# A change to a kernel

A Trainium2 kernel in Tile. Each change is traced through the code before it is run; then its result is given, and at the end why.

## The reference

~~~python
import jax, jax.numpy as jnp
from jax import lax
import numpy as np
D_MODEL = 1024
BATCH = 1
SEQ = 2048
DEPTH = 1
DEC_BATCH = 8
DEC_SEQ = 1
PAST_LEN = 512
PAGE_SIZE = 128
D_MIX = D_MODEL
D_ATT = D_MIX // 2
D_CHK = D_MIX - D_ATT
HEAD_DIM = 64
N_HEADS = D_ATT // HEAD_DIM
CHUNK = 128
CH_GROUP = 128
N_GROUPS = D_CHK // CH_GROUP
Q_BLOCK = 128
EPS = 1e-6
SCALE = HEAD_DIM ** -0.5
SPLIT_IDX = (D_ATT, 2 * D_ATT, 3 * D_ATT, 3 * D_ATT + N_HEADS, 4 * D_ATT + N_HEADS,
             4 * D_ATT + N_HEADS + D_CHK, 4 * D_ATT + N_HEADS + 2 * D_CHK)
D_IN = 4 * D_ATT + N_HEADS + 3 * D_CHK
kernel_name = 'hymba_fox_chunk_gmlp_decode_step'
def rms_norm(x, g):
    xf = x.astype(jnp.float32)
    y = xf * lax.rsqrt(jnp.mean(xf * xf, axis=-1, keepdims=True) + EPS)
    return (y * g.astype(jnp.float32)).astype(x.dtype)
def branch_inputs(x, g_norm, w_in, b_f, g_q, g_k, g_v):
    B, S, _ = x.shape
    h = rms_norm(x, g_norm)
    p = h @ w_in
    q, k, v, fz, za, u, gv, zc = jnp.split(p, SPLIT_IDX, axis=-1)
    q = rms_norm(q.reshape(B, S, N_HEADS, HEAD_DIM), g_q)
    k = rms_norm(k.reshape(B, S, N_HEADS, HEAD_DIM), g_k)
    v = v.reshape(B, S, N_HEADS, HEAD_DIM)
    logf = jax.nn.log_sigmoid((fz + b_f).astype(jnp.float32))
    u = u.reshape(B, S, N_GROUPS, CH_GROUP)
    gv = rms_norm(gv.reshape(B, S, N_GROUPS, CH_GROUP), g_v.reshape(N_GROUPS, CH_GROUP))
    return q, k, v, logf, za, u, gv, zc
def fox_prompt(q, k, v, logf):
    f32 = jnp.float32
    B, S, H, Dh = q.shape
    c = jnp.cumsum(logf, axis=1).transpose(0, 2, 1)
    kf = k.astype(f32)
    vf = v.astype(f32)
    qf = q.astype(f32)
    pos_k = jnp.arange(S)
    def block(i):
        start = i * Q_BLOCK
        qb = lax.dynamic_slice_in_dim(qf, start, Q_BLOCK, axis=1)
        cb = lax.dynamic_slice_in_dim(c, start, Q_BLOCK, axis=2)
        s = jnp.einsum('bqhd,bkhd->bhqk', qb, kf) * SCALE
        s = s + cb[:, :, :, None] - c[:, :, None, :]
        pos_q = start + jnp.arange(Q_BLOCK)
        s = jnp.where(pos_k[None, :] <= pos_q[:, None], s, -jnp.inf)
        pr = jax.nn.softmax(s, axis=-1)
        return jnp.einsum('bhqk,bkhd->bqhd', pr, vf)
    o = lax.map(block, jnp.arange(S // Q_BLOCK))
    return o.transpose(1, 0, 2, 3, 4).reshape(B, S, H, Dh)
def fox_sample(q, k, v, logf, k_past, v_past, logf_past):
    f32 = jnp.float32
    P = k_past.shape[1]
    T = q.shape[1]
    kk = jnp.concatenate([k_past.astype(f32), k.astype(f32)], axis=1)
    vv = jnp.concatenate([v_past.astype(f32), v.astype(f32)], axis=1)
    c = jnp.cumsum(jnp.concatenate([logf_past.astype(f32), logf], axis=1), axis=1).transpose(0, 2, 1)
    s = jnp.einsum('bqhd,bkhd->bhqk', q.astype(f32), kk) * SCALE
    s = s + c[:, :, P:, None] - c[:, :, None, :]
    mask = jnp.arange(P + T)[None, :] <= (P + jnp.arange(T))[:, None]
    s = jnp.where(mask, s, -jnp.inf)
    pr = jax.nn.softmax(s, axis=-1)
    return jnp.einsum('bhqk,bkhd->bqhd', pr, vv)
def chunk_mix(gv, w_s, b_s):
    B, S, G, C = gv.shape
    n = -(-S // CHUNK)
    vp = jnp.pad(gv, ((0, 0), (0, n * CHUNK - S), (0, 0), (0, 0))).reshape(B, n, CHUNK, G, C)
    w = w_s * jnp.tril(jnp.ones((CHUNK, CHUNK), w_s.dtype))
    s = jnp.einsum('gts,bnsgc->bntgc', w, vp) + b_s.T[None, None, :, :, None]
    return s.reshape(B, n * CHUNK, G, C)[:, :S]
def merge(x, attn, za, mix, u, zc, w_out):
    B, S, _ = x.shape
    a = attn.astype(x.dtype).reshape(B, S, D_ATT) * jax.nn.silu(za)
    m = (u * mix.astype(x.dtype)).reshape(B, S, D_CHK) * jax.nn.silu(zc)
    return x + jnp.concatenate([a, m], axis=-1) @ w_out
def setup_inputs(seed: int = 0) -> dict:
    key = jax.random.key(seed)
    ks = jax.random.split(key, 16)
    f32 = jnp.float32
    n_pages = PAST_LEN // PAGE_SIZE
    n_used = DEC_BATCH * n_pages
    n_phys = n_used + (n_used + 3) // 4
    nrm = jax.random.normal
    x_prompt = nrm(ks[0], (BATCH, SEQ, D_MODEL), f32)
    x_sample = nrm(ks[1], (DEC_BATCH, DEC_SEQ, D_MODEL), f32)
    cache_k = nrm(ks[2], (DEPTH, n_phys, PAGE_SIZE, N_HEADS, HEAD_DIM), f32)
    cache_v = nrm(ks[3], (DEPTH, n_phys, PAGE_SIZE, N_HEADS, HEAD_DIM), f32)
    cache_logf = jax.nn.log_sigmoid(3.0 + nrm(ks[4], (DEPTH, n_phys, PAGE_SIZE, N_HEADS), f32))
    page_table = jax.random.permutation(ks[5], n_phys)[:n_used].reshape(DEC_BATCH, n_pages).astype(jnp.int32)
    g_norm = 1.0 + 0.02 * nrm(ks[6], (DEPTH, D_MODEL), f32)
    w_in = nrm(ks[7], (DEPTH, D_MODEL, D_IN), f32) * D_MODEL ** -0.5
    b_f = 3.0 + 0.5 * nrm(ks[8], (DEPTH, N_HEADS), f32)
    g_q = 1.0 + 0.02 * nrm(ks[9], (DEPTH, HEAD_DIM), f32)
    g_k = 1.0 + 0.02 * nrm(ks[10], (DEPTH, HEAD_DIM), f32)
    g_v = 1.0 + 0.02 * nrm(ks[11], (DEPTH, D_CHK), f32)
    w_s = nrm(ks[12], (DEPTH, N_GROUPS, CHUNK, CHUNK), f32) * CHUNK ** -0.5
    b_s = 1.0 + 0.1 * nrm(ks[13], (DEPTH, N_GROUPS, CHUNK), f32)
    w_out = nrm(ks[14], (DEPTH, D_MIX, D_MODEL), f32) * D_MIX ** -0.5
    return {'x_prompt': x_prompt, 'x_sample': x_sample, 'cache_k': cache_k, 'cache_v': cache_v,
            'cache_logf': cache_logf, 'page_table': page_table, 'g_norm': g_norm, 'w_in': w_in,
            'b_f': b_f, 'g_q': g_q, 'g_k': g_k, 'g_v': g_v, 'w_s': w_s, 'b_s': b_s, 'w_out': w_out}
def reference(x_prompt, x_sample, cache_k, cache_v, cache_logf, page_table, g_norm, w_in,
              b_f, g_q, g_k, g_v, w_s, b_s, w_out):
    DB = x_sample.shape[0]
    P = page_table.shape[1] * PAGE_SIZE
    xp, xs = x_prompt, x_sample
    kp_l, vp_l, lp_l, ks_l, vs_l, ls_l, gs_l = [], [], [], [], [], [], []
    for l in range(DEPTH):
        q, k, v, logf, za, u, gv, zc = branch_inputs(xp, g_norm[l], w_in[l], b_f[l], g_q[l], g_k[l], g_v[l])
        attn = fox_prompt(q, k, v, logf)
        mix = chunk_mix(gv, w_s[l], b_s[l])
        xp = merge(xp, attn, za, mix, u, zc, w_out[l])
        kp_l.append(k); vp_l.append(v); lp_l.append(logf)
        q2, k2, v2, logf2, za2, u2, gv2, zc2 = branch_inputs(xs, g_norm[l], w_in[l], b_f[l], g_q[l], g_k[l], g_v[l])
        k_past = cache_k[l][page_table].reshape(DB, P, N_HEADS, HEAD_DIM)
        v_past = cache_v[l][page_table].reshape(DB, P, N_HEADS, HEAD_DIM)
        logf_past = cache_logf[l][page_table].reshape(DB, P, N_HEADS)
        attn2 = fox_sample(q2, k2, v2, logf2, k_past, v_past, logf_past)
        mix2 = chunk_mix(gv2, w_s[l], b_s[l])
        xs = merge(xs, attn2, za2, mix2, u2, zc2, w_out[l])
        ks_l.append(k2); vs_l.append(v2); ls_l.append(logf2); gs_l.append(gv2)
    k_prompt = jnp.stack(kp_l); v_prompt = jnp.stack(vp_l); logf_prompt = jnp.stack(lp_l)
    k_sample = jnp.stack(ks_l); v_sample = jnp.stack(vs_l); logf_sample = jnp.stack(ls_l)
    gv_sample = jnp.stack(gs_l)
    return (xp, xs, k_prompt, v_prompt, logf_prompt, k_sample, v_sample, logf_sample, gv_sample)
_drawn_inputs = setup_inputs
def setup_inputs(seed=0):
    import zlib
    import numpy as np
    out = dict(_drawn_inputs(seed))
    spreads = {}
    factors = {'cache_logf': 3.08, 'g_norm': 2.721, 'g_q': 25.047, 'g_v': 7.463}
    for name, (base, spread) in spreads.items():
        noise = np.random.default_rng([zlib.crc32(name.encode()), seed]).standard_normal(out[name].shape)
        drawn = base * np.exp(spread * noise) if base else spread * noise
        out[name] = __import__('jax').numpy.asarray(drawn.astype(out[name].dtype))
    for name, factor in factors.items():
        out[name] = (out[name] * factor).astype(out[name].dtype)
    return out
~~~

## The kernel

This version passes the check below. Parts that the changes do not touch are left out, as marked.

~~~python
from contextlib import ExitStack
from itertools import chain
import concourse.bass as bass
import concourse.tile as tile
from concourse import bass_utils, mybir
from concourse.masks import make_identity
from concourse._compat import with_exitstack
F32 = mybir.dt.float32
F32R = mybir.dt.float32r
BF16 = mybir.dt.bfloat16
I32 = mybir.dt.int32
AF = mybir.ActivationFunctionType
ALU = mybir.AluOpType
AX = mybir.AxisListType
PSUM = bass.MemoryType.PSUM
DRAM = bass.MemoryType.DRAM
P = 128
SEQ = 2048
D = 1024
KT = D // P
NT = SEQ // P
NH = 8
HD = 64
NG = 4
EPS = 1e-6
SCALE = HD ** -0.5
BIG = 1e30
DB = 8
NPG = 4
D_IN = 3592
OQ, OK, OV, OF = 0, 512, 1024, 1536
OZA, OU, OGV, OZC = 1544, 2056, 2568, 3080
NCP = 2
FILL = 0.38
FILL7 = 0.38
LAG = 5600.0
AVLAG = 3
NPAIR = 5
WK = 10
FGAP = 1800.0
NSC = 2
NTP = 3
NAV = 2
KB0 = (0, 4, 12, 24)
QCS = (0, 1, 2, 3)
POOLSUM = (0, 1, 2, 3)
AHEAD = 0.6
QLEAD = 4
PRE = 1.2
DEC = (3300, 10000, 8000, 28000)
DSTART = 2
OAHEAD = 2
KORDER = (4, 5, 6, 7, 0, 1, 2, 3)
WOENG = ('act',)
OFIRST = 1
PAIRS = (14,)
KSTART = 8
NBET = 2
GLAG = 2500.0
RLAG = 2500.0
LAG2 = [0.0] * 14 + [1500.0, 6000.0]
TLAG = 1300.0
TLAG0 = 1300.0
ACLAG = 4000.0
@with_exitstack
def hymba_step(ctx, tc, x_prompt, x_sample, cache_k, cache_v, cache_logf, page_table, g_norm, w_in,
               b_f, g_q, g_k, g_v, w_s, b_s, w_out,
               y_prompt, y_sample, k_prompt, v_prompt, logf_prompt,
               k_sample, v_sample, logf_sample, gv_sample):
    nc = tc.nc
    n_phys = cache_k.shape[1]
    x = x_prompt[0]
    xs = x_sample.rearrange("b s d -> (b s) d")
    w = w_in[0]
    wo = w_out[0]
    y = y_prompt[0]
    ys = y_sample.rearrange("b s d -> (b s) d")
    k_out = k_prompt[0, 0].rearrange("s h d -> s (h d)")
    v_out = v_prompt[0, 0].rearrange("s h d -> s (h d)")
    lf_out = logf_prompt[0, 0]
    ks_out = k_sample[0].rearrange("b s h d -> (b s) (h d)")
    vs_out = v_sample[0].rearrange("b s h d -> (b s) (h d)")
    lfs_out = logf_sample[0].rearrange("b s h -> (b s) h")
    gvs_out = gv_sample[0].rearrange("b s g c -> (b s) (g c)")
    ck = cache_k[0].rearrange("n p h d -> n p (h d)")
    cv = cache_v[0].rearrange("n p h d -> n p (h d)")
    clf = cache_logf[0]
    const = ctx.enter_context(tc.tile_pool(name="const", bufs=1))
    big = ctx.enter_context(tc.tile_pool(name="big", bufs=16))
    med = ctx.enter_context(tc.tile_pool(name="med", bufs=11))
    wk = ctx.enter_context(tc.tile_pool(name="wk", bufs=WK))
    sm = ctx.enter_context(tc.tile_pool(name="sm", bufs=12))
    dr = ctx.enter_context(tc.tile_pool(name="dr", bufs=1, space=DRAM))
    cnt = [0]
    def tname(t):
        cnt[0] += 1
        return f"{t}_{cnt[0]}"
    def s8(dt=F32, t="s8"):
        return big.tile([P, 2048], dt, tag="s8", name=tname(t))
    def s4(dt=F32, t="s4"):
        return med.tile([P, D], dt, tag="s4", name=tname(t))
    def raw2():
        return med.tile([P, 512], F32, tag="raw", bufs=3, name=tname("raw"))
    def s2(dt=F32, t="s2"):
        return wk.tile([P, 512], dt, tag="t2", name=tname(t))
    def small(n):
        return sm.tile([P, 8], F32, tag="sm", name=tname("sm"))[:, :n]
    pool_of = {}
    def bank(tag, n=512):
        pool, bufs = pool_of[tag]
        return pool.tile([P, n], F32, tag=tag, bufs=bufs, name=tname(tag))
    class Pe:
        clock = 0.0
        waiting = []
        given = 0
        decode, steps = 1e12, None
    def pe(ns):
        Pe.clock += ns
    def later(ns, fn):
        Pe.given += 1
        Pe.waiting.append((Pe.clock + ns, Pe.given, fn))
        Pe.waiting.sort(key=lambda w_: w_[:2])
    def pump(all_=False):
        while Pe.waiting and (all_ or Pe.waiting[0][0] <= Pe.clock):
            Pe.waiting.pop(0)[2]()
        if not all_ and Pe.clock >= Pe.decode:
            Pe.decode = Pe.clock + (next(Pe.steps, None) or 1e12)
    def mm(out, lhsT, rhs, start, stop, ns):
        nc.tensor.matmul(out, lhsT, rhs, start=start, stop=stop)
        pe(ns)
    def transpose(out, in_, idn):
        nc.tensor.transpose(out, in_, idn)
        pe(109)
    ctx.enter_context(tc.manual_schedule(engines={mybir.EngineType.PE}))
    zero1 = const.tile([P, 1], F32, name="zero1")
    nc.vector.memset(zero1, 0.0)
    nc.scalar.activation(sm.tile([P, 8], F32, tag="sm", name="junk0")[:, :1], zero1, AF.Square, bias=zero1)
    ident = const.tile([P, P], F32, name="ident")
    make_identity(nc, ident)
    identb = const.tile([P, P], BF16, name="identb")
    nc.vector.tensor_copy(identb, ident)
    maskf = s2(t="maskf")[:, :P]
    nc.gpsimd.memset(maskf, 0.0)
    nc.gpsimd.affine_select(maskf, maskf, pattern=[[-1, P]], compare_op=ALU.is_ge, fill=BIG,
                            base=0, channel_multiplier=1)
    maskb = const.tile([P, 2, P], BF16, name="maskb")
    nc.vector.tensor_copy(maskb[:, 0], maskf)
    maskg = s2(t="maskg")[:, :P]
    nc.gpsimd.memset(maskg, 0.0)
    nc.gpsimd.affine_select(maskg, maskg, pattern=[[1, P]], compare_op=ALU.is_ge, fill=BIG,
                            base=0, channel_multiplier=-1)
    nc.vector.tensor_copy(maskb[:, 1], maskg)
    mhalf = const.tile([P, 8], F32, name="mhalf")
    nc.gpsimd.memset(mhalf, -0.5)
    pt_sb = const.tile([1, DB * NPG], I32, name="pt_sb")
    gT = const.tile([P, KT], F32, name="gT")
    nc.scalar.dma_start(gT, g_norm[0].rearrange("(k p) -> p k", p=P), allow_slow_non_contiguous=True)
    gqk = const.tile([P, 2, HD], F32, name="gqk")
    bfb = const.tile([P, NH], F32, name="bfb")
    gvT = const.tile([P, NG], F32, name="gvT")
    bsb = const.tile([P, NG, P], F32, name="bsb")
    w00 = const.tile([DB, NG], F32, name="w00")
    fz_all = const.tile([P, NT, NH], F32, name="fz_all")
    last = const.tile([NH, 4], F32, name="last")
    kbias = const.tile([P, NH, 40], F32, name="kbias")
    qref = const.tile([P, NH, 4], F32, name="qref")
    wst = s4(F32R, "wst").rearrange("s (g t) -> s g t", g=NG)
    hTs = const.tile([P, KT, 40], F32R, name="hTs")
    qk_hi = dr.tile([2 * 512, SEQ], F32, name="qk_hi")
    qk_lo = dr.tile([2 * 512, SEQ], F32, name="qk_lo")
    v_st = dr.tile([SEQ, NH, P], F32, name="v_st")
    mixT = dr.tile([512, SEQ], F32, name="mixT")
    mT = dr.tile([512, SEQ], F32, name="mT")
    zT = dr.tile([512, SEQ], F32, name="zT")
    aT = dr.tile([2, 512, SEQ], F32, name="aT")
    cT = dr.tile([NH, SEQ], F32, name="cT")
    rT = dr.tile([NH, SEQ], F32, name="rT")
    p_s = dr.tile([DB, D_IN], F32, name="p_s")
    q_s = dr.tile([DB, 512], F32, name="q_s")
    kept = dr.tile([P, 512], F32, name="kept")
    ones_d = dr.tile([2, SEQ], F32, name="ones_d")
    mrow = dr.tile([NH, 2, SEQ], F32, name="mrow")
    lastd = dr.tile([NH, 4], F32, name="lastd")
    tiny = dr.tile([3, DB, NH], F32, name="tiny")
    def rstd_of(ss, n, rows, inv_n):
        r = small(n)[:rows]
        nc.gpsimd.tensor_scalar(r, ss, inv_n, EPS, op0=ALU.mult, op1=ALU.add)
        nc.gpsimd.tensor_tensor(r, r, mhalf[:rows, :n], op=ALU.pow)
        return r
    def split(hi, lo, src, eng):
        if eng == "act":
            nc.scalar.copy(hi, src)
        elif eng == "dve":
            nc.vector.tensor_copy(hi, src)
        else:
            nc.gpsimd.tensor_scalar(hi, src, 1.0, 0.0, op0=ALU.mult, op1=ALU.add)
        nc.vector.tensor_tensor(lo, src, hi.bitcast(F32), op=ALU.subtract)
    def split_weights(hi, lo, src, g, eng):
        if eng == "act":
            nc.scalar.activation(hi, src, AF.Copy, scale=g)
        else:
            nc.gpsimd.tensor_scalar(hi, src, g, 0.0, op0=ALU.mult, op1=ALU.add)
        nc.vector.scalar_tensor_tensor(lo, src, g, hi.bitcast(F32), op0=ALU.mult, op1=ALU.subtract)
    def log_sigmoid(out, z, rows, n, take):
        a, b, c, e = (take(n)[:rows] for _ in range(4))
        nc.vector.tensor_scalar(a, z, -1.0, None, op0=ALU.mult)
        nc.vector.tensor_tensor(a, a, z, op=ALU.min)
        nc.scalar.activation(e, a, AF.Exp, bias=zero1[:rows])
        yield
        nc.vector.tensor_scalar(b, e, 2.0, None, op0=ALU.add)
        nc.vector.reciprocal(b, b)
        yield
        nc.vector.tensor_tensor(b, b, e, op=ALU.mult)
        nc.vector.tensor_tensor(a, b, b, op=ALU.mult)
        yield
        nc.vector.tensor_scalar(c, a, 1.0 / 17.0, None, op0=ALU.mult)
        nc.vector.tensor_scalar(b, b, 2.0, None, op0=ALU.mult)
        for k in range(15, 1, -2):
            nc.vector.scalar_tensor_tensor(c, c, 1.0 / k, a, op0=ALU.add, op1=ALU.mult)
# ... lines 220 to 222 left out
        yield
        nc.vector.scalar_tensor_tensor(out, z, 0.0, c, op0=ALU.min, op1=ALU.subtract)
    def load_unit(segs, raws=None, between=None):
        n = sum(m for _, m in segs)
        out = []
        for k in range(KT):
            if k % 2 == 0:
                hi, lo = (s4(F32R, t)[:, :2 * n].rearrange("p (k f) -> p k f", k=2) for t in ("wh", "wl"))
            raw = (raws[k] if raws else raw2())[:, :n]
            c0 = 0
            for (o, m) in segs:
                nc.sync.dma_start(raw[:, c0:c0 + m], w[k * P:(k + 1) * P, o:o + m])
                c0 += m
            if between and k == NBET:
                between()
            split_weights(hi[:, k % 2], lo[:, k % 2], raw, gT[:, k:k + 1], "pool" if k % 2 else "act")
            out.append((hi[:, k % 2], lo[:, k % 2]))
        return out
    hT = []
    def norm_tile(xa, xv, rows=P):
        nc.sync.dma_start(xv, xa)
        junk = wk.tile([P, D], BF16, tag="t2", name=tname("junk"))[:rows]
        ss = small(1)[:rows]
        nc.scalar.activation(junk, xv, AF.Square, bias=zero1[:rows], accum_out=ss)
        r = rstd_of(ss, 1, rows, 1.0 / D)
        nc.vector.tensor_scalar(xv, xv, r, None, op0=ALU.mult)
        return xv
    xpair = {}
    def norm_prompt(i):
        if i < NT - 4:
            if i % 2 == 0:
                xpair[i // 2] = s8(t="xp")
            xv = xpair[i // 2][:, (i % 2) * D:(i % 2 + 1) * D]
        else:
            xv = s4(t="xt")
        return norm_tile(x[i * P:(i + 1) * P], xv)
    def turn_tile(i, hv):
# ... lines 260 to 263 left out
        for b in range(2):
# ... lines 265 to 269 left out
            p3 = pt.rearrange("p (k t) -> p k t", k=4)
            sl = (slice(None), slice(None), slice(j * P, (j + 1) * P))
            split(hi[sl], lo[sl], p3, "act")
    def turn_sample(hv):
        pt = bank("tp")
        for k in range(KT):
            transpose(pt[:, k * DB:(k + 1) * DB], hv[:, k * P:(k + 1) * P], ident[:DB, :DB])
        p3 = pt[:, :KT * DB].rearrange("p (k t) -> p k t", k=KT)
        nc.vector.memset(hTs.bitcast(F32), 0.0)
        split(hTs[:, :, 0:DB], hTs[:, :, 32:32 + DB], p3, "act")
    def together(*gens):
        gens = list(gens)
        while gens:
            for g in list(gens):
                if next(g, None) is None:
                    gens.remove(g)
                else:
                    pump()
    def tok_products(unit, n, i):
        t = slice((i % 4) * P, (i % 4 + 1) * P)
        po = bank("acc")
        for k in range(KT):
            wh, wl = unit[k]
            hi, lo = (a[:, k % 4, t] for a in hT[i // 4][k // 4])
            mm(po[:, :n], hi, wh, k == 0, False, n * 0.422)
            mm(po[:, :n], hi, wl, False, False, n * 0.422)
            mm(po[:, :n], lo, wh, False, k == KT - 1, n * 0.422)
            yield 1
        return po
    def sample_products(unit, n, segs):
        po = bank("acc")
        for k in range(KT):
            wh, wl = unit[k]
            mm(po[:40, :n], hTs[:, k], wh, k == 0, False, n * 0.422)
            mm(po[:40, :n], hTs[:, k], wl, False, k == KT - 1, n * 0.422)
            yield 1
        t = s2()
# ... lines 307 to 309 left out
        for (o, m) in segs:
            nc.gpsimd.dma_start(p_s[:, o:o + m], t[:DB, c0:c0 + m])
            c0 += m
    def norm_factors(src, n, width, rows=P):
        sq = s2(t="sq")[:rows, :n * width]
        nc.scalar.activation(sq, src, AF.Square, bias=zero1[:rows])
        ss = small(n)[:rows]
        nc.vector.tensor_reduce(ss, sq.rearrange("p (n d) -> p n d", n=n), axis=AX.X, op=ALU.add)
        return rstd_of(ss, n, rows, 1.0 / width)
    def scaled(src, r, n, width, rows=P):
        o = s2(t="nrm")[:rows]
        ov = o[:, :n * width].rearrange("p (n d) -> p n d", n=n)
        nc.vector.tensor_tensor(ov, src.rearrange("p (n d) -> p n d", n=n),
                                r.unsqueeze(2).to_broadcast([rows, n, width]), op=ALU.mult)
        return o, ov
    def mul_g(ov, a, b, gap, width, rows=P):
        nc.vector.tensor_tensor(ov[:, a:b], ov[:, a:b], gap.unsqueeze(1).to_broadcast([rows, b - a, width]),
                                op=ALU.mult)
    def qkv_tile(u, unit, i):
        po = yield from tok_products(unit, 392 if u == 3 else 384, i)
        t0 = i * P
        hs = list(range(6 * u, 6 * u + 6))
# ... lines 332 to 347 left out
                def turn():
                    pt = bank("tp")
                    for j in range(m // 2):
                        transpose(pt[:, j * P:(j + 1) * P], o[:, j * P:(j + 1) * P], ident)
                    hi, lo = s2(F32R, "qkh")[:, :cols], s2(F32R, "qkl")[:, :cols]
                    split(hi, lo, pt[:, :cols], "act")
                    for src, dst in ((hi, qk_hi), (lo, qk_lo)):
                        nc.sync.dma_start(dst[f0:f0 + cols, t0:t0 + P].rearrange("(j p) t -> p j t", p=P),
                                          src.rearrange("p (j t) -> p j t", t=P).bitcast(F32))
                later(LAG + LAG2[i] - RLAG, turn)
            later(RLAG, scale)
        if nv:
# ... lines 360 to 364 left out
            for a in range(0, nv, 4):
                b = min(nv, a + 4)
                sv = s2(F32R, "vs")[:, :(b - a) * P].rearrange("p (n e) -> p n e", e=P)
                pv = po[:, c0 + a * HD:c0 + b * HD].rearrange("p (n d) -> p n d", d=HD)
# ... lines 369 to 372 left out
    def gv_tile(unit, i):
# ... lines 374 to 376 left out
        def scale():
            o, _ = scaled(po, r, NG, P)
            split(hi, lo, o, "act")
        def mix():
            mx = s2(t="mx")
            mx3 = mx.rearrange("c (g t) -> c g t", g=NG)
            for b in range(2):
                pm = bank("pm").rearrange("c (g t) -> c g t", g=2)
                for g2 in range(2):
                    g = 2 * b + g2
                    mm(pm[:, g2], hi[:, g * P:(g + 1) * P], wst[:, g], True, False, 109)
                    mm(pm[:, g2], lo[:, g * P:(g + 1) * P], wst[:, g], False, True, 109)
                for g2 in range(2):
                    g = 2 * b + g2
# ... lines 391 to 397 left out
    def feat_steps(po, unit, f0, cp):
        for k in range(KT):
            wh, wl = unit[k]
            a, b = wh[:, f0:f0 + P], wl[:, f0:f0 + P]
            hi, lo = (t[:, k % 4] for t in hT[cp][k // 4])
            mm(po, a, hi, k == 0, False, 216)
            mm(po, a, lo, False, False, 216)
            mm(po, b, hi, False, k == KT - 1, 216)
            yield 648
    def twice_silu(po):
        th, sz = s2(t="th"), s2(t="sz")
        nc.scalar.activation(th, po, AF.Tanh, bias=zero1, scale=0.5)
        nc.vector.scalar_tensor_tensor(sz, th, 1.0, po, op0=ALU.add, op1=ALU.mult)
        return sz
    def cols_of(t, f, cp):
        return t[f * P:(f + 1) * P, cp * 512:(cp + 1) * 512]
    def u_steps(unit, f0, f, cp, tag, mx):
        nc.sync.dma_start(mx, cols_of(mixT, f, cp))
        po = bank(tag)
        yield from feat_steps(po, unit, f0, cp)
        nc.vector.scalar_tensor_tensor(mx, mx, 0.5, po, op0=ALU.mult, op1=ALU.mult)
    def zc_steps(unit, f0, f, cp, tag, mx):
        po = bank(tag)
        yield from feat_steps(po, unit, f0, cp)
        sz = twice_silu(po)
        nc.gpsimd.tensor_tensor(mx, mx, sz, op=ALU.mult)
        nc.sync.dma_start(cols_of(mT, f, cp), mx)
    def za_steps(unit, f0, f, cp, tag):
        po = bank(tag)
        yield from feat_steps(po, unit, f0, cp)
        nc.sync.dma_start(cols_of(zT, f, cp), twice_silu(po))
# ... lines 429 to 437 left out
        steps = log_sigmoid(lf, fz_all.rearrange("p n h -> p (n h)"), P, NT * NH, lambda n: s2(t="lsig")[:, :n])
        def step():
            if next(steps, 1) is None:
                later(GLAG, step)
            else:
                nc.sync.dma_start(lf_out.rearrange("(n p) h -> p n h", p=P), lf3, allow_slow_non_contiguous=True)
                later(3000, turn)
# ... lines 445 to 471 left out
    B = DB
    BH = DB * NH
    am_s = dr.tile([B, D], F32, name="am_s")
    z_s = dr.tile([B, 512], F32, name="z_s")
    o_s = dr.tile([B, 512], F32, name="o_s")
    def silu2(z):
        th = s2(t="th")[:B]
        nc.scalar.activation(th, z, AF.Tanh, bias=zero1[:B], scale=0.5)
        nc.vector.scalar_tensor_tensor(th, th, 1.0, z, op0=ALU.add, op1=ALU.mult)
        return th
    def from_ps(o, n=512):
        t = s2(t="ps")[:B, :n]
        nc.sync.dma_start(t, p_s[:, o:o + n])
        return t
# ... lines 486 to 501 left out
    def decode_qk():
# ... lines 503 to 530 left out
        nc.sync.dma_start(tiny[0], lf2)
    dmas = [None, None]
    def page_loads(b, gs, jobs):
        prev = dmas.pop(0)
        for g in gs:
            at = pt_sb[0:1, b * NPG + g:b * NPG + g + 1]
            with (tc.issue_after(prev.ins) if prev is not None else ExitStack()):
                reg = nc.sync.value_load(at, min_val=0, max_val=n_phys - 1)
            for src, dst in jobs:
                ins = nc.sync.dma_start(dst(g), src[bass.ds(reg, 1)].rearrange("o p f -> (o p) f"))
        dmas.append(ins)
    def gates_and_scores(t):
        return (t[:, i * NPG * BH:(i + 1) * NPG * BH].rearrange("p (n m) -> p n m", n=NPG) for i in range(2))
    def decode_scores():
        keep = s2(t="keep")
        lfp, sc = gates_and_scores(keep)
        for b in range(B):
# ... lines 548 to 550 left out
            for g in range(NPG):
                kb = s2(t="kb")
                page_loads(b, (g,), [(ck, lambda g: kb), (clf, lambda g: lfp[:, g, hs])])
                nc.gpsimd.tensor_tensor(kb, kb, qb, op=ALU.mult)
                nc.vector.tensor_reduce(sc[:, g, hs], kb.rearrange("p (n d) -> p n d", n=NH), axis=AX.X, op=ALU.add)
                yield DEC[0]
        nc.sync.dma_start(kept, keep)
    def decode_attention():
# ... lines 559 to 579 left out
        nc.vector.tensor_tensor(own[:, 0:1], own[:, 0:1], cc[:, 511:512], op=ALU.add)
        nc.vector.tensor_reduce(own[:, 2:3], lg, axis=AX.X, op=ALU.min)
        nc.vector.tensor_tensor(own[:, 2:3], own[:, 2:3], own[:, 0:1], op=ALU.min)
        nc.scalar.activation(lg, lg, AF.Exp, bias=own[:, 2:3], scale=-1.0, accum_out=own[:, 3:4])
        nc.scalar.activation(own[:, 4:5], own[:, 0:1], AF.Exp, bias=own[:, 2:3], scale=-1.0)
        nc.vector.tensor_tensor(own[:, 5:6], own[:, 3:4], own[:, 4:5], op=ALU.add)
        nc.vector.reciprocal(own[:, 6:7], own[:, 5:6])
        nc.vector.tensor_scalar(lg, lg, own[:, 6:7], None, op0=ALU.mult)
        nc.vector.tensor_tensor(own[:, 7:8], own[:, 4:5], own[:, 6:7], op=ALU.mult)
        nc.sync.dma_start(tiny[2].rearrange("b (h o) -> (b h) o", o=1), own[:, 7:8])
# ... lines 590 to 594 left out
        onef, oner = keep[:, 768:776], const.tile([P, 8], F32R, name="oner")
        nc.vector.memset(onef, 1.0)
        nc.vector.tensor_copy(oner, onef)
        for b in range(B):
# ... lines 599 to 608 left out
            def summed(b=b, hi=hi, lo=lo):
                po = bank("tp")
                mm(po[:8], oner, hi, True, False, 216)
                mm(po[:8], oner, lo, False, True, 216)
                t = s2(t="ob")[:1]
                nc.scalar.copy(t, po[:1])
                nc.sync.dma_start(o_s[b:b + 1], t)
# ... lines 616 to 632 left out
    def out_sample(am):
# ... lines 634 to 643 left out
        for f in range(2):
            po = bank("sc")
            for k in range(KT):
                wh, wl = wo_hl[k, f]
                mm(po[:40], amT[:, k], wh, k == 0, False, 216)
                mm(po[:40], amT[:, k], wl, False, k == KT - 1, 216)
            t = s2(t="so")[:B]
            nc.scalar.copy(t, po[32:32 + B])
# ... lines 652 to 655 left out
    def fill_weights(o):
        hi, lo = (s4(F32R, t).rearrange("p (k f) -> p k f", k=KT) for t in ("fh", "fl"))
        for half in range(2):
            raw = raw2().rearrange("p (k f) -> p k f", k=4)
            nc.sync.dma_start(raw, w[half * 512:(half + 1) * 512, o:o + P].rearrange("(k p) f -> p k f", p=P))
            for k in range(4):
                kk = 4 * half + k
                nc.gpsimd.tensor_scalar(raw[:, k], raw[:, k], gT[:, kk:kk + 1], 0.0, op0=ALU.mult, op1=ALU.add)
            sl = slice(4 * half, 4 * half + 4)
            nc.gpsimd.tensor_scalar(hi[:, sl], raw, 1.0, 0.0, op0=ALU.mult, op1=ALU.add)
            nc.gpsimd.tensor_tensor(lo[:, sl], raw, hi[:, sl].bitcast(F32), op=ALU.subtract)
        return [(hi[:, k], lo[:, k]) for k in range(KT)]
    def filler():
        jobs = [(o + f * P, f) for f in range(4) for o in (OZA, OU, OZC)] if NCP < 4 else []
        nxt = fill_weights(jobs[0][0]) if jobs else None
        mxs = {}
        units = []
        for n, (o, f) in enumerate(jobs):
# ... lines 674 to 679 left out
            for cp in range(NCP, 4):
                if n % 3 == 0:
                    yield from za_steps(unit, 0, f, cp, "fl")
                elif n % 3 == 1:
                    mxs[cp] = s2(t="mxu")
                    yield from u_steps(unit, 0, f, cp, "fl", mxs[cp])
                else:
                    yield from zc_steps(unit, 0, f, cp, "fl", mxs.pop(cp))
                yield 0
        for cp in range(NCP, 4):
# ... lines 690 to 695 left out
            yield 0
            while "k2" not in heads.get(NH - 1, {}):
                yield -1
            load_out_weights(0)
    def fillers():
        yield from filler()
        load_out_weights(1)
        yield from out_tiles()
    fgen = fillers()
    debt, hold = [0.0], [0.0]
    def fill(ns):
        debt[0] += ns
        while debt[0] > 0 and Pe.clock >= hold[0]:
            got = next(fgen, None)
            if got is None or got < 0:
                debt[0] = 0.0
                return
            if got == 0:
                hold[0] = Pe.clock + FGAP
            debt[0] -= got
    def load_keys(h):
        k1, nb = s8(F32R, "k1"), s8(t="nb")
        b = 512 + h * HD
        nc.sync.dma_start(k1[:HD].bitcast(F32), qk_hi[b:b + HD])
        nc.sync.dma_start(k1[HD:].bitcast(F32), qk_lo[b:b + HD])
        nc.sync.dma_start(nb, cT[h].partition_broadcast(P))
        return dict(h=h, k1=k1, nb=nb)
    def load_values(hd):
        k2, vst = s8(F32R, "k2"), s8(F32R, "vst")
        h = hd["h"]
        b = 512 + h * HD
        nc.sync.dma_start(k2[:HD].bitcast(F32), qk_hi[b:b + HD])
        nc.sync.dma_start(k2[HD:HD + 2].bitcast(F32), ones_d)
        v3 = vst.rearrange("p (n e) -> p n e", e=P)
        nc.sync.dma_start(v3.bitcast(F32), v_st[:, h].rearrange("(n p) e -> p n e", p=P))
        hd.update(k2=k2, vst=v3)
    def pieces(nk):
        n = (nk + 511) // 512
        if nk % n == 0 and (nk // n) % 2 == 0 and nk // n >= 256:
            return [(a * (nk // n), nk // n) for a in range(n)]
        return [(a * 512, min(512, nk - a * 512)) for a in range(n)]
    def load_queries(h, c):
        while (h, c) not in shifted:
            if next(mgen, None) is None:
                pump(all_=True)
        t = s4(F32R, "q2")
        a, cs = h * HD, slice(c * 512, (c + 1) * 512)
        nc.sync.dma_start(t[:HD, :512].bitcast(F32), qk_hi[a:a + HD, cs])
        nc.sync.dma_start(t[HD:, :512].bitcast(F32), qk_hi[a:a + HD, cs])
        nc.sync.dma_start(t[:HD, 512:].bitcast(F32), qk_lo[a:a + HD, cs])
        nc.sync.dma_start(t[HD:HD + 2, 512:].bitcast(F32), mrow[h, :, cs])
        return t
    def load_hi(h, c):
        t = s4(F32R, "q1")
        a, cs = h * HD, slice(c * 1024, (c + 1) * 1024)
        nc.sync.dma_start(t[:HD].bitcast(F32), qk_hi[a:a + HD, cs])
        nc.sync.dma_start(t[HD:].bitcast(F32), qk_hi[a:a + HD, cs])
        return t
    def maxima(hd):
        h = hd["h"]
        mn = sm.tile([P, NT], F32, tag="mn", bufs=2, name=tname("mn"))
        nxt = load_hi(h, 0)
        for c in range(2):
# ... lines 759 to 761 left out
            for i in range(8 * c, 8 * c + 8):
                part = small(4)
                cut = pieces((i + 1) * P)
                for n, (c0, m) in enumerate(cut):
                    sp = bank("tp")[:, :m]
                    end = n == len(cut) - 1
                    mm(sp, q[:, (i % 8) * P:(i % 8 + 1) * P], hd["k1"][:, c0:c0 + m], True, not end, max(m, 256) * 0.422)
                    if end:
                        mm(sp[:, m - P:], identb, maskb[:, 0], False, True, 56)
                    nc.vector.tensor_tensor_reduce(out=sp, in0=sp, in1=hd["nb"][:, c0:c0 + m], scale=1.0,
                                                   scalar=(3.0e38 if n == 0 else part[:, n - 1:n]),
                                                   op0=ALU.add, op1=ALU.min,
                                                   accum_out=mn[:, i:i + 1] if end else part[:, n:n + 1])
                    yield m * 0.422
                if i % 4 == 3:
                    shifts(h, i // 4, mn)
    shifted = set()
    def shifts(h, c, mn):
        mx = sm.tile([P, 2, 4], F32R, tag="mx", bufs=2, name=tname("mx"))
# ... lines 781 to 785 left out
        def turn():
            shifted.add((h, c))
            pt = bank("tp")
            transpose(pt[:8, :P], mx.rearrange("p r n -> p (r n)").bitcast(F32), ident)
            t = s2(t="mt")[:8, :P]
            nc.scalar.copy(t, pt[:8, :P])
            for r in range(2):
                nc.sync.dma_start(mrow[h, r, c * 512:(c + 1) * 512].rearrange("(n p) -> n p", p=P), t[4 * r:4 * r + 4])
        later(1500, turn)
    avq = []
    def run_av(keep):
        while len(avq) > keep:
            avq.pop(0)()
    due = {}
    nt = [0]
    qload = {}
    def flush(slot, fn=None):
        if slot in due and fn in (None, due[slot]):
            due.pop(slot)()
    def values(hd):
        h = hd["h"]
        for at, c in enumerate(QCS):
            q = qload.pop((h, c))
            acc = accs[at % 2]
            st = {}
            for kt in range(4 * c + 4):
                if kt == 4 * c + 4 - QLEAD:
                    to = (h, QCS[at + 1]) if at < 3 else (h + 1, QCS[0])
                    if to[0] < NH:
                        qload[to] = load_queries(*to)
                n0 = max(0, kt - 4 * c) * P
                ns = max(512 - n0, 256) * 0.422
                sp = bank("sc")
                ks = slice(kt * P, (kt + 1) * P)
                mm(sp[:, n0:], hd["k1"][:, ks], q[:, n0:512], True, False, ns)
                if kt >= 4 * c:
                    mm(sp[:, n0:n0 + P], identb, maskb[:, 1], False, False, 56)
                mm(sp[:, n0:], hd["k2"][:HD + 2, ks], q[:HD + 2, 512 + n0:], False, True, ns)
                if kt == 0:
                    flush(at % 2)
                p = acc if kt == 0 else s2(t="p")
                nc.scalar.activation(p[:, n0:], sp[:, n0:], AF.Exp, bias=kbias[:, h, KB0[c] + kt:KB0[c] + kt + 1], scale=-1.0)
                pair = ring[nt[0] % NPAIR]
                nt[0] += 1
                hi, lo = pair[:, :512], pair[:, 512:]
                split(hi[:, n0:], lo[:, n0:], p[:, n0:], "act")
                if kt > 0:
                    (nc.gpsimd if c in POOLSUM else nc.vector).tensor_tensor(acc[:, n0:], acc[:, n0:], p[:, n0:], op=ALU.add)
                def step(kt=kt, hi=hi, lo=lo, n0=n0, ns=ns, acc=acc, c=c, st=st, at=at):
                    if kt == 0:
                        st["av"] = bank("av")
                    av, fin = st["av"], kt == 4 * c + 3
                    mm(av[:, n0:], hd["vst"][:, kt], hi[:, n0:], kt == 0, False, ns)
                    mm(av[:, n0:], hd["vst"][:, kt], lo[:, n0:], False, fin, ns)
                    if fin:
                        t = s2(t="at")
                        nc.scalar.copy(t, av)
                        for e in range(2):
                            o = h * HD
                            nc.sync.dma_start(aT[e, o:o + HD, c * 512:(c + 1) * 512], t[e * HD:(e + 1) * HD])
                        def add_up():
                            pt = bank("tp")
                            for j in range(4):
                                transpose(pt[:, j * P:(j + 1) * P], acc[:, j * P:(j + 1) * P], ident)
                            rs = small(4)
                            nc.vector.tensor_reduce(rs, pt.rearrange("p (j k) -> p j k", j=4), axis=AX.X, op=ALU.add)
                            nc.vector.reciprocal(rs, rs)
                            def done():
                                pt = bank("tp")
                                transpose(pt[:4, :P], rs, ident)
                                t = s2(t="rt")[:4, :P]
                                nc.scalar.copy(t, pt[:4, :P])
                                nc.sync.dma_start(rT[h, c * 512:(c + 1) * 512].rearrange("(n p) -> n p", p=P), t)
                                if h == NH - 1:
                                    finished[0] += 1
                                    for i in range(OFIRST if finished[0] == 1 else 0):
                                        prepare(i)
                            later(2000, done)
                        due[at % 2] = add_up
                        later(ACLAG, lambda: flush(at % 2, add_up))
                avq.append(step)
                c0 = Pe.clock
                run_av(AVLAG)
                yield 2 * ns + Pe.clock - c0
    MT = 17408 * 0.422
    VT = 17408 * 0.422 * 4
    heads = {}
    def all_maxima():
        for h in range(NH):
            yield from maxima(heads[h])
            if h + 1 < NH:
                load_values(heads[h + 1])
    wo_hl = {}
    def load_out_weights(f):
        for n, k in enumerate(KORDER):
            if n % 2 == 0:
                t = s8(F32R, "wo")
            hi, lo = (t[:, (2 * (n % 2) + r) * 512:(2 * (n % 2) + r + 1) * 512] for r in range(2))
            raw = raw2()
            nc.sync.dma_start(raw, wo[k * P:(k + 1) * P, f * 512:(f + 1) * 512])
            split(hi, lo, raw, WOENG[n % len(WOENG)])
            wo_hl[k, f] = hi, lo
    def rows_of(t, t0):
        return t[:, t0:t0 + P].rearrange("(k p) t -> p k t", p=P)
    def out_inputs(i):
# ... lines 891 to 899 left out
        for o in range(2):
            nc.sync.dma_start(r4[o * HD:(o + 1) * HD], rv[o].partition_broadcast(HD))
        nc.gpsimd.tensor_tensor(a4, a4, b4, op=ALU.add)
        nc.gpsimd.tensor_tensor(z4, z4, r4, op=ALU.mult)
        nc.vector.scalar_tensor_tensor(a4, a4, 0.5, z4, op0=ALU.mult, op1=ALU.mult)
        am = s8(F32R, "am")
# ... lines 906 to 909 left out
    def out_products(i, hi, lo, tags):
        xy = s4(t="xy")
        nc.sync.dma_start(xy, x[i * P:(i + 1) * P])
        for f in range(2):
            fs = slice(f * 512, (f + 1) * 512)
            po = bank(tags[f])
            for n, k in enumerate(KORDER):
                wh, wl = wo_hl[k, f]
                mm(po, hi[:, k], wh, n == 0, False, 216)
                mm(po, hi[:, k], wl, False, False, 216)
                mm(po, lo[:, k], wh, False, n == KT - 1, 216)
                yield 648
            nc.vector.tensor_tensor(xy[:, fs], xy[:, fs], po, op=ALU.add)
# ... lines 923 to 928 left out
    def prepare(i):
        if i < NT and i not in ins and finished[0] > i // 4:
            ins[i] = out_inputs(i)
    last_phase = [False]
    def out_tiles():
        am = gs = None
        for i in range(NT):
            prepare(i)
            while i not in ins :
                yield -1
                prepare(i)
            for n in range(1, OAHEAD + 1):
                prepare(i + n)
            if i == DSTART:
                Pe.decode, Pe.steps = Pe.clock, decode_attention()
                decode_gate()
            if i == 13:
                for _ in Pe.steps:
                    pass
                pump(all_=True)
                am = decode_out()
            if i == 14:
                gs = out_sample(am)
                next(gs)
            yield from out_products(i, *ins.pop(i), ("sc", "av") if last_phase[0] else ("fl", "fl"))
            if i == 14:
                next(gs, None)
    mgen = all_maxima()
    SEGS = [[(0, 384)], [(384, 384)], [(768, 384)], [(1152, 392)],
            [(OGV, 512)], [(OU, 256), (OZC, 256)], [(OU + 256, 256), (OZC + 256, 256)], [(OZA, 512)]]
    WID = [sum(m for _, m in s) for s in SEGS]
    order = [3, 0, 1, 2, 4, 5, 6, 7]
    with ExitStack() as p1:
        psa = p1.enter_context(tc.tile_pool(name="psa", bufs=2, space=PSUM, reuse_waits="tile"))
        pool_of.update(acc=(psa, 4), tp=(psa, 2), pm=(psa, 2))
        normd = {0: norm_prompt(0)}
        raws = [s8(t="wraw") for _ in range(2)]
        units = {order[0]: load_unit(SEGS[order[0]], [raws[k // 4][:, (k % 4) * 512:(k % 4 + 1) * 512]
                                                      for k in range(KT)],
                                     lambda: turn_tile(0, normd.pop(0)))}
        normd[1] = norm_prompt(1)
        nc.sync.dma_start(pt_sb, page_table.rearrange("b n -> (b n)").unsqueeze(0))
        nc.sync.dma_start(gqk[:, 0], g_q[0].partition_broadcast(P))
        nc.sync.dma_start(gqk[:, 1], g_k[0].partition_broadcast(P))
        nc.vector.tensor_scalar(gqk[:, 0], gqk[:, 0], -SCALE, None, op0=ALU.mult)
        nc.sync.dma_start(bfb, b_f[0].partition_broadcast(P))
        nc.sync.dma_start(gvT, g_v[0].rearrange("(g c) -> c g", g=NG), allow_slow_non_contiguous=True)
        nc.sync.dma_start(bsb.rearrange("p g t -> p (g t)"),
                            b_s[0].rearrange("g t -> (g t)").partition_broadcast(P))
        nc.sync.dma_start(w00, w_s[0][:, 0, 0].partition_broadcast(DB), allow_slow_non_contiguous=True)
        wsr = s2(t="wsr")
        wsr3 = wsr.rearrange("t (g s) -> t g s", g=NG)
        nc.gpsimd.dma_start(wsr3, w_s[0].rearrange("g t s -> t g s"))
        nc.gpsimd.affine_select(wsr3, wsr3, pattern=[[0, NG], [-1, P]], compare_op=ALU.is_ge, fill=0.0,
                                base=0, channel_multiplier=1)
        def mix_weights():
            wsp = bank("tp")
            for g in range(NG):
                transpose(wsp[:, g * P:(g + 1) * P], wsr[:, g * P:(g + 1) * P], ident)
            wsp3 = wsp.rearrange("s (g t) -> s g t", g=NG)
            split(wst[:, :, :P], wst[:, :, P:], wsp3, "act")
        for pos, u in enumerate(order):
            unit = units.pop(u)
            nxt = order[pos + 1] if pos + 1 < len(order) else None
            group = []
            if u <= 4:
                for i in range(NT):
                    if pos == 0:
                        if i + 2 < NT:
                            normd[i + 2] = norm_prompt(i + 2)
                        if i + 1 == NT - 1:
                            pump(all_=True)
                            turn_tile(i + 1, normd.pop(i + 1))
                        elif i + 1 < NT - 1:
                            later(TLAG if i else TLAG0, lambda i=i: turn_tile(i + 1, normd.pop(i + 1)))
                        if i == 2:
                            mix_weights()
                            sample = norm_tile(xs, s4(t="xt")[:DB], DB)
                            later(12000, lambda: turn_sample(sample))
                    group.append(qkv_tile(u, unit, i) if u <= 3 else gv_tile(unit, i))
                    if i == NT - 2:
                        group.insert(0, sample_products(unit, WID[u], SEGS[u]))
                    if u == 4 and i == KSTART:
                        Pe.decode, Pe.steps = Pe.clock, chain(decode_qk(), decode_scores())
                    if i not in (PAIRS if pos else (NT - 2,)):
                        together(*group)
                        group = []
                    if i == (NT - 2 if pos == 0 else 7):
                        units[nxt] = load_unit(SEGS[nxt])
                if u == 3:
                    gates()
            else:
                for cp in range(NCP):
                    for f in range(2):
                        if u < 7:
                            mx = s2(t="mxu")
                            of = 2 * (u - 5) + f
                            group = [u_steps(unit, f * P, of, cp, "acc", mx),
                                     zc_steps(unit, 256 + f * P, of, cp, "acc", mx)]
                        else:
                            group = [za_steps(unit, g * P, g, cp, "acc") for g in (2 * f, 2 * f + 1)]
                        if cp == NCP - 1 and f == 1:
                            group.insert(0, sample_products(unit, WID[u], SEGS[u]))
                        together(*group)
                    if u == 7 and cp == 0:
                        heads[0] = load_keys(0)
                        load_values(heads[0])
                    if cp == 0 and nxt is not None:
                        units[nxt] = load_unit(SEGS[nxt])
        for _ in Pe.steps:
            pass
        pump(all_=True)
    psb = ctx.enter_context(tc.tile_pool(name="psb", bufs=1, space=PSUM, reuse_waits="tile"))
    pool_of.update(sc=(psb, NSC), tp=(psb, NTP), av=(psb, NAV), fl=(psb, 1))
    aux = s8(F32R, "aux")
    ring = [aux[:, :D], aux[:, D:]] + [s4(F32R, "pair") for _ in range(NPAIR - 2)]
    accs = [s2(t="acc") for _ in range(2)]
    mdone = 0.0
    while mdone < AHEAD * MT:
        c = next(mgen)
        mdone += c
        fill(c * PRE)
        pump()
    qload[0, QCS[0]] = load_queries(0, QCS[0])
    for h in range(NH):
        if h + 1 < NH:
            heads[h + 1] = load_keys(h + 1)
        vdone = 0.0
        for c in values(heads[h]):
            vdone += c
            fill(c * (FILL if h < NH - 1 else FILL7))
            pump()
            while mdone / MT < min(h + vdone / VT + AHEAD, NH):
                m = next(mgen, None)
                if m is None:
                    mdone = NH * MT
                    break
                mdone += m
                fill(m * (FILL if h < NH - 1 else FILL7))
                pump()
    run_av(0)
    pump(all_=True)
    hold[0] = 0.0
    last_phase[0] = True
    for _ in fgen:
        pump()
_INS = ['x_prompt', 'x_sample', 'cache_k', 'cache_v', 'cache_logf', 'page_table', 'g_norm', 'w_in',
        'b_f', 'g_q', 'g_k', 'g_v', 'w_s', 'b_s', 'w_out']
_OUTS = [((1, 2048, 1024), 'float32'), ((8, 1, 1024), 'float32'), ((1, 1, 2048, 8, 64), 'float32'),
         ((1, 1, 2048, 8, 64), 'float32'), ((1, 1, 2048, 8), 'float32'), ((1, 8, 1, 8, 64), 'float32'),
         ((1, 8, 1, 8, 64), 'float32'), ((1, 8, 1, 8), 'float32'), ((1, 8, 1, 4, 128), 'float32')]
def kernel(**inputs):
    import numpy as _np
    import concourse.bacc as _bacc
    import concourse.tile as _tile
    from concourse import mybir as _mybir
    from concourse.bass_utils import run_bass_kernel_spmd as _run
    nc = _bacc.Bacc("TRN2", target_bir_lowering=False, num_devices=1)
    arrays, args = {}, []
    for name in _INS:
        a = _np.ascontiguousarray(inputs[name])
        arrays[f"in_{name}_dram"] = a
        args.append(nc.dram_tensor(f"in_{name}_dram", a.shape, _mybir.dt.from_np(a.dtype), kind="ExternalInput").ap())
    for i, (shape, dtype) in enumerate(_OUTS):
        dt = _mybir.dt.from_np(_np.dtype(dtype))
        args.append(nc.dram_tensor(f"out_{i}_dram", shape, dt, kind="ExternalOutput").ap())
# ... lines 1095 to 1099 left out
~~~

## The check

Each version is built for the chip and then run in the instruction-level simulator with its race detector on. The run must end, and the outputs must be finite and agree with the reference within bounds. A version can fail by a data race, a semaphore race, a deadlock, NaN or inf, wrong values, a read of memory that it has not written, or a refusal by the build. The simulator fills memory that was never written with NaN and refuses most reads of bytes that still belong to an earlier tile. Tile gives a tile its slot at its first write; tiles of one tag take their slots in the order in which the code first writes them, while other ready work may be reordered; a deadlock over slots is found when the kernel is built.

## Change 1, to the kernel above

~~~diff
--- before.py
+++ after.py
@@ -818,13 +818,14 @@
                 sp = bank("sc")
                 ks = slice(kt * P, (kt + 1) * P)
                 mm(sp[:, n0:], hd["k1"][:, ks], q[:, n0:512], True, False, ns)
-                if kt >= 4 * c:
-                    mm(sp[:, n0:n0 + P], identb, maskb[:, 1], False, False, 56)
                 mm(sp[:, n0:], hd["k2"][:HD + 2, ks], q[:HD + 2, 512 + n0:], False, True, ns)
                 if kt == 0:
                     flush(at % 2)
                 p = acc if kt == 0 else s2(t="p")
                 nc.scalar.activation(p[:, n0:], sp[:, n0:], AF.Exp, bias=kbias[:, h, KB0[c] + kt:KB0[c] + kt + 1], scale=-1.0)
+                if kt >= 4 * c:
+                    nc.gpsimd.affine_select(p[:, n0:n0 + P], p[:, n0:n0 + P], pattern=[[1, P]], compare_op=ALU.is_ge,
+                                            fill=0.0, base=0, channel_multiplier=-1)
                 pair = ring[nt[0] % NPAIR]
                 nt[0] += 1
                 hi, lo = pair[:, :512], pair[:, 512:]
~~~

### Trace

1. The diff has two hunks, both in `values`.
   - Removed: the PE matmul `mm(sp[:, n0:n0 + P], identb, maskb[:, 1], False, False, 56)`, which added 1e30 to non-causal entries of the PSUM tile `sp` (tag "sc") when `kt >= 4 * c`.
   - Added: `nc.gpsimd.affine_select` in place on `p[:, n0:n0 + P]`, after the Exp and before `split`. `p` is F32 in SBUF: `accs[at % 2]` at kt = 0, otherwise a slot of tag "t2".

2. PSUM group after the removal. The k1 matmul has start True and covers columns n0 to 511 of one bank. The k2 matmul has start False, stop True, over the same columns. The first sets and the second adds. The Trainium skill's PSUM page describes this as clearing the bits once and then accumulating. The middle member was neither first nor last, so the group stays whole.

3. Is the new instruction legal? Its operands are `p`, in SBUF, on GpSimd, with no PSUM operand. In-place F32 `affine_select` over 128 columns matches the setup form `nc.gpsimd.affine_select(maskf, maskf, ...)`. Width: at c = 0, kt = 3, n0 = 384, the columns are 384 to 511, inside the 512.

4. Is the triangle the right way round? `sp` has keys from `k1[:, ks]` on partitions and queries on columns. The select keeps column j on partition p where j - p >= 0, so query at or after key, and fills 0.0 elsewhere. The removed mask came from `maskg`: pattern `[[1, P]]`, base 0, multiplier -1, fill BIG. That is the same region, and exp(-1e30) is 0. The selected values agree.

5. Order of accesses. Trips:
   - c = 0, kt = 0: `p = acc`; Exp writes, the select rewrites columns 0 to 127, then `split` reads.
   - c = 0, kt = 1: n0 = 128; Exp, select, `split`, then `acc[:, 128:] += p[:, 128:]`.
   - c = 1, kt = 2: 2 < 4, no select.
   - c = 3, kt = 15: n0 = 384, last select.

   Tile records write-after-write and read-after-write on `p` and inserts the ACT to Pool, Pool to ACT and Pool to DVE waits. At kt = 0 `flush(at % 2)` is traced before the overwrite of `acc`, as before. The following Pool add reads `p` after the select wrote it, a read-after-write that Tile records and orders too. No unordered pair appears.

6. Slots and clock. No tile is added. `Pe.clock` advances 56 less on each of the 4 diagonal trips per c, so `later` callbacks may land a trip later. `flush`, `run_av` and the load triggers remain tied to kt or to the queue. No printed line makes a cycle from this.

7. Does the Exp see a bounded argument now? It computes `exp(-sp + kbias)`. The row shift is loaded by `t[HD:HD + 2, 512:]` from `mrow`, fed by `mn`. In `maxima`, `mm(sp[:, m - P:], identb, maskb[:, 0], False, True, 56)` still masks, and `cut = pieces((i + 1) * P)` ends at the diagonal tile. The shift is therefore the maximum over causal keys only. The lines inside `shifts` are left out, but nothing printed brings future keys into `mn`. For a future key the exponent is its score minus the causal maximum, with no upper bound of 0.

8. How large can that get? The input factors give `g_q` near 25. q and k are RMS-normalised over 64 features, so a score has a standard deviation near 25 × 8 / 8 = 25. The gate adds c_q - c_k, which is positive for a future key. With `g_norm` near 2.72 and b_f near 3, logf averages roughly -0.3, hence about +38 across a 128-key tile.
   Query 0 has one causal key, so its shift is its own score. Among 127 future keys the best score is around 60, plus up to 38, minus a self score of spread 25. F32 exp overflows past about 88.7. Eight heads and every early row of 16 diagonal tiles give many chances, so overflow in some entry is close to certain.

9. Does the select come in time? The activation writes `p[:, n0:]` with inf in future-key entries first; `affine_select` only afterwards. It replaces rather than multiplies, so inf × 0 does not arise, and `split` and `acc` see zeros. The final outputs could therefore remain finite. The inf still stands in an SBUF tile as an instruction's result, which removing the BIG addition no longer prevents.

10. Weighing. Legality, geometry, PSUM flags and ordering close. What remains is the overflow of Exp on non-causal entries, met at the first diagonal tiles (h = 0, c = 0) or soon after and independent of schedule. The doubt is whether an inf overwritten immediately is caught; the check counts inf on the way. The forecast is a failure by inf out of the Exp, with passing as the alternative.

Verdict before the run: it produces NaN or inf (chance of passing: 27 in 100).

### Result

The version produced NaN or inf.

~~~text
NonfiniteError: dt.float32@sc_1115_6450_set:[[512, 128], [1, 512]]_acted has 16 nonfinite elements, 0.0244140625%
~~~

## Trying a fix

Step 8 found this fault: the unmasked Exp overflows for future keys. The message's `sc` tile has 128 x 512 elements, and 16 of them are 0.0244%. A repair must bound the full exponent, kbias included, before Exp; after it, the select comes too late.

~~~diff
--- before.py
+++ after.py
@@ -823,5 +823,9 @@
                     flush(at % 2)
                 p = acc if kt == 0 else s2(t="p")
-                nc.scalar.activation(p[:, n0:], sp[:, n0:], AF.Exp, bias=kbias[:, h, KB0[c] + kt:KB0[c] + kt + 1], scale=-1.0)
+                kb = kbias[:, h, KB0[c] + kt:KB0[c] + kt + 1]
+                if kt >= 4 * c:
+                    nc.vector.tensor_scalar(sp[:, n0:], sp[:, n0:], kb, -80.0, op0=ALU.subtract, op1=ALU.max)
+                    kb = zero1
+                nc.scalar.activation(p[:, n0:], sp[:, n0:], AF.Exp, bias=kb, scale=-1.0)
                 if kt >= 4 * c:
                     nc.gpsimd.affine_select(p[:, n0:n0 + P], p[:, n0:n0 + P], pattern=[[1, P]], compare_op=ALU.is_ge,
~~~

On diagonal trips `sp - kbias` is floored at -80, so Exp sees at most 80 and gives about 5.5e34, finite. Causal exponents stay near or below 0 and keep their values; the select still writes zeros over the rest. No tile, slot or PSUM group is added. The new risk is one more VectorE pass over the `sc` bank between the k2 matmul and Exp, which Tile orders by its dependencies. A second hidden fault in the select is the smaller doubt. Chance of passing: 87 in 100.

The patched version passed the check.

The run confirms that Exp gives no inf or NaN and that the outputs agree; the patched version was not run on a chip. The patch removes the overflow that the check reports: it floors the exponent's negative. It keeps the select, and the PE matmul stays removed. The select overwrites the same future-key entries with or without the floor, so the floor satisfies the check's rule on the activation's result and likely leaves the outputs as they were. It gives up the direct step from the k2 matmul to Exp on diagonal trips. That causal exponents stay near or below 0 rests on left-out lines of `shifts`.

## Why change 1 failed

The deciding rule, that an activation's result must be finite even if it is overwritten at once, comes from the message. Before the change, BIG (1e30) entered `sp` ahead of Exp, and `scale=-1.0` turned it into an exponent of about -1e30, so future keys gave 0.

On a chip, `affine_select` with `fill=0.0` would replace those entries before `split` and `acc` read them, so likely only the checker objects. This is not run.

The trace in hindsight. Step 8 decided it, with step 7 supplying the missing bound and step 9 the order. Recounted: score spread 25.047 × 8 / 8, about 25; gate about 128 × 0.3 = 38; 16 diagonal tiles per head.

Step 1 is false in "two hunks": one is printed, holding two edits. Step 6 is incomplete in tying `flush` only to kt or to the queue: `later(ACLAG, lambda: flush(at % 2, add_up))` also runs it by `Pe.clock`. Neither affects the outcome.

Step 7 rested partly on lines 781 to 785 of `shifts`, which are left out. The first result settles the doubt of step 10: an inf out of the Exp that is overwritten at once is still reported. The patched version bears this out, since it keeps the select after Exp and passes once the exponent is bounded.

To carry over. When a mask moves from before an Exp to after it, check whether the row shift bounds the masked entries too. If it covers only causal keys, put the input scales in and compare the exponent with 88.7.
